# A change to a kernel

A Trainium2 kernel in raw Bass. Each change is traced through the code before it is run; then its result is given, and at the end why.

## The inputs

From the reference program:

~~~python
D_MODEL = 1024
BATCH = 1
SEQ = 512
DEPTH = 1
MEM_LEN = 256
RET_HEADS = 4
RET_HEAD_DIM = 128
RET_WIDTH = RET_HEADS * RET_HEAD_DIM
DIFF_HEADS = 4
DIFF_HALF_DIM = 64
DIFF_V_DIM = 2 * DIFF_HALF_DIM
DIFF_WIDTH = DIFF_HEADS * DIFF_V_DIM
MIX_WIDTH = RET_WIDTH + DIFF_WIDTH
IN_COLS = 4 * RET_WIDTH + 3 * DIFF_WIDTH
MEM_HEADS = 4
MEM_HEAD_DIM = D_MODEL // MEM_HEADS
D_FF = 2816
CHUNK = 128
Q_BLOCK = 128
EPS = 1e-6
NEG_BIG = -1e30
NEG_INF = -1e30
BIG = 1e30
NSA_HEADS = 16
NSA_GROUPS = 4
NSA_HPG = NSA_HEADS // NSA_GROUPS
NSA_DH = 64
NSA_SCALE = NSA_DH ** -0.5
CMP_BLOCK = 32
CMP_STRIDE = 16
CMP_HIDDEN = 128
SEL_BLOCK = 64
SEL_TOPK = 16
N_LOCAL_FORCED = 2
WINDOW = 512
SEL_QBLOCK = 32
WIN_QBLOCK = 128
ML_HEADS = 4
ML_DH = 128
ML_CHUNK = 64
CONV_WIDTH = 4
MEM_DH = 128
MEM_SCALE = MEM_DH ** -0.5
D_FF_2 = -(-8 * D_MODEL // (3 * 256)) * 256
N_BRANCH = 3
NSA_Q = NSA_HEADS * NSA_DH
NSA_KV = NSA_GROUPS * NSA_DH
ML_W = ML_HEADS * ML_DH
def setup_inputs(seed=0):
    out = dict(first_inputs(seed))
    for name, value in second_inputs(seed + 1).items():
        if name != "x":
            out[name + "_2"] = value
    return out
def setup_inputs(seed=0):
    import zlib
    import numpy as np
    out = dict(_drawn_inputs(seed))
    spreads = {}
    factors = {'norm_ffn1': 3.304,
     'ret_norm': 5.545,
     'diff_q_norm': 4.184,
     'diff_k_norm': 4.155,
     'diff_norm': 3.497,
     'norm_mem_q': 8.0,
     'norm_mem_kv': 8.0,
     'mem_q_norm': 8.0,
     'mem_k_norm': 8.0,
     'norm_ffn2': 6.054,
     'cmp_pe_k_2': 64.0,
     'ml_conv_b_2': 28.545,
     'g_mem_2': 5.377,
     'cmp_w1_k_2': 5.018,
     'cmp_w2_k_2': 5.064,
     'cmp_pe_v_2': 8.0,
     'ml_head_g_2': 8.0}
    for name, (base, spread) in spreads.items():
        noise = np.random.default_rng([zlib.crc32(name.encode()), seed]).standard_normal(out[name].shape)
        drawn = base * np.exp(spread * noise) if base else spread * noise
        out[name] = __import__('jax').numpy.asarray(drawn.astype(out[name].dtype))
    for name, factor in factors.items():
        out[name] = (out[name] * factor).astype(out[name].dtype)
    return out
~~~

## The kernel

This version passes the check below. Parts that the changes do not touch are left out, as marked.

~~~python
from contextlib import ExitStack, contextmanager
import numpy as np
import concourse.bass as bass
from concourse import mybir
F32 = mybir.dt.float32
F32R = mybir.dt.float32r
ACT = mybir.ActivationFunctionType
ALU = mybir.AluOpType
AX = mybir.AxisListType
P = 128
D = 1024
T = 512
M = 256
KD = D // P
# ... lines 15 to 21 left out
CMP_L, CMP_S, CMP_N = 32, 16, 31
GATE_COLS = 56
GROUPS = 4
LAM_INIT = 0.2
SLOTS = 6
RING = 4
# ... lines 28 to 35 left out
G_FFN1, G_MIX, G_MEMQ, G_MEMKV, G_FFN2, G_OUT, G_PRE2, G_MEM2, G_POST2, G_PREF2, G_POSTF2 = range(0, 88, 8)
# ... lines 37 to 52 left out
NORM = dict(stats=1, free3=1, rcp=1, roots=1, spreads=1, h32s=KD, hhis=KD, hlos=KD)
RAW = dict(stats=1, free3=1, rcp=1, roots=1, spreads=1, hhis=KD, hlos=KD)
QUERY_RAW = dict(stats=1, free3=1, hhis=KD, hlos=KD)
START = dict(squares=KD, gsums=KD - 2)
# ... lines 57 to 63 stand in the diff
PAIR_REST = dict(panels=4, products=16, highs=14, splits=8, vlows=6, vsums=6, diffs=2, seeds=2, snaps=4, joined=4,
                 silus=2, hiddens=2, gmade=2, free0=1, free1=1, free2=1, free4=1, free5=1, free6=1,
                 hgains=KD, tsums=4, thighs=4, tlows=4)
DOWN = len(CHUNKS) * KD
LONGER = (KD, 3 * KD)
TAIL = 4
FFN_DOWN = dict(products=DOWN, splits=DOWN, highs=DOWN, hhis=KF, hlos=KF, squares=KD, sums=KD - 1,
                longer=len(LONGER), **{f"free{b}": 1 for b in range(8)})
OUT_X = dict(products=8, splits=8, highs=8, hhis=KD, hlos=KD, xs=8, squares=8, sums=8)
OUT_Z = dict(products=8, splits=8, highs=8, hhis=KD, hlos=KD, free0=4, free1=4, squares=KD, sums=KD - 1)
ADD_Z = dict(stats=1, free3=1, free7=1, rcp=1, roots=1, spreads=1, dve=KD, xs=KD, squares=KD)
ADD_Z_LAST = dict(stats=1, free3=1, free7=1, rcp=1, roots=1, spreads=1, dve=KD, xs=KD)
MEM_NORM = dict(msums=1, stats=1, free3=1, rcp=1, rinv=1, mems=1)
MIX = dict(products=36, splits=36, highs=36, free0=8, free1=8, free2=7, free3=2, free4=25, free5=25, free6=18, free7=8,
# ... lines 78 to 84 left out
MEMA = dict(products=16, splits=16, highs=16, free0=4, free1=4, free2=4, free4=4, free5=4, free6=8, free7=4, stats=4,
            spreads=4, sqs=8, rcp=4, rinv=4, normed=4, scores=8, negmax=8, dve=20, probs=8, turned=8, outs=8, hhis=KD,
            hlos=KD, plows=3, xs=8, squares=KD, sums=KD - 1, cleared=1)
CMP = dict(products=4, splits=4, highs=4, free0=2, free1=2, dve=1, acts=2, stats=2, free3=2, turned=2, free6=2)
STEPS = 16 * GROUPS
QUARTERS = STEPS // 4
NSA = dict(products=16, splits=16, highs=16, free0=7, free1=9, free2=9, qkhighs=3 * GROUPS, free3=STEPS + 1, free4=STEPS + 1,
           free5=STEPS, free6=STEPS + 1, free7=2 * GROUPS, twins=GROUPS, cscores=GROUPS, cmps=GROUPS, cexps=GROUPS,
# ... lines 93 to 108 left out
def panels_finished(s):
    made = 3 * 24 + sum(sum(woven_records(a)) for a in range(5, s))
# ... lines 111 to 140 left out
    def at(self, name, more=0):
        value = self.base.get(name, 0) + more
        if self.turn is not None and self.events.get(name, 0):
            value = self.turn * self.events[name] + value
        return value
# ... lines 146 to 148 left out
        for slot, k in slot_loads(events):
# ... lines 150 to 158 left out
def build(nc, xT, memT, mem2T, par, con, tab, headtab, w8, w7, w4, gatew, cmpw1, cmpw2, outT):
    with ExitStack() as ctx:
# ... lines 161 to 166 left out
        bank = [ctx.enter_context(nc.psum_tensor(f"bank{b}", [P, 512], F32)) for b in range(8)]
        x = sb("x", KD, T)
        hhi, hlo = sbr("hhi", KD, T), sbr("hlo", KD, T)
# ... lines 170 to 178 left out
        slot = [sb(f"slot{s}", KD, P) for s in range(RING)]
        slot += [hid[:, t:t + 2, :].rearrange("p a (b c) -> p (a b) c", c=P) for t in (16, 20)]
        parts = [sbr(f"parts{s}", 2, KD, P) for s in range(2)]
# ... lines 182 to 195 left out
        PT, PT_r = twofold("PT", TT, T)
# ... lines 197 to 241 left out
        memory_parts = (hid_r[:, 16:20, :].rearrange("p (c a) (b n) -> p c (a b) n", c=2, n=P), parts[0], parts[1])
        mem_high, mem_low = (hid_r[:, 4 * c:4 * c + 4, :].rearrange("p a (b m) -> p (a b) m", b=2) for c in range(2))
        merge_parts = (parts[0], parts[1], parts[0], quarter, parts[1], quarter)
# ... lines 245 to 250 left out
                    hid_r[:, 20, :], hid_r[:, 13, :]]
        mix_low = [hid_r[:, k, :] for k in range(KD)]
        third = PT_r[:, :, :].rearrange("p (c a) (b n) -> p c (a b) n", c=2, n=P)
# ... lines 254 to 259 stand in the diff
            return a.rearrange("p (b t) -> p b t", t=HT)
        t_sum = [quarters(hid[:, a:a + 2, :]) for a in (16, 18, 20, 6)]
        t_high = [quarters(PT_r[:, 0:2, :]), quarters(qs_r[:, :, :]), quarters(o_r[:, :, :]), hhi[:, 0:HK, HT:T]]
        t_low = [quarters(PT_r[:, 2:4, :]), quarters(ks_r[:, :, :]),
                 (flat_quarters(vs_r[:, :]), flat_quarters(silu_r[:, 2, :])), hlo[:, 0:HK, HT:T]]
        w_parts = [tuple(parts[s // 2][:, c, HK * (s % 2):HK * (s % 2) + HK, :] for c in range(2)) for s in range(4)]
# ... lines 266 to 308 left out
        products = sem("panel_products")
# ... lines 310 to 323 left out
        hlos = sem("h_low_parts")
# ... lines 325 to 347 left out
        highs = sem("panel_high_parts")
        splits = sem("panels_split")
# ... lines 350 to 353 left out
        silus = sem("gates_activated")
        msteps = sem("memory_square_steps")
        gscaled = sem("gates_scaled_by_the_norm")
# ... lines 357 to 526 left out
        def _(pool):
# ... lines 528 to 542 left out
            def split(nth, j, product=None, kt=KD, load=1, halves=False, pieces=1, pair=None):
                if product != "act":
                    pool.wait_ge(loaded[j], 16 * n.at(f"loads{j}", load))
                    pool.wait_ge(products, n.at("products", product))
                pair = parts[nth % 2] if pair is None else pair
                w, (high, low) = slot[j][:, 0:kt, :], (pair[:, c, 0:kt, :] for c in range(2))
                if product != "act":
                    pool.tensor_tensor(high, w, nought.unsqueeze(2).to_broadcast([P, KD, P]), ALU.add).then_inc(highs, 1)
                pool.wait_ge(highs, n.at("highs", nth + 1))
                if halves:
                    pool.tensor_tensor(low[:, 0:4, :], w[:, 0:4, :], high[:, 0:4, :].bitcast(F32),
                                       ALU.subtract).then_inc(longer, 1)
                    w, high, low = w[:, 4:kt, :], high[:, 4:kt, :], low[:, 4:kt, :]
                step = kt // pieces
                for at in range(0, kt - step, step):
                    some = slice(at, at + step)
                    pool.tensor_tensor(low[:, some, :], w[:, some, :], high[:, some, :].bitcast(F32), ALU.subtract)
                if pieces > 1:
                    w, high, low = (t[:, kt - step:kt, :] for t in (w, high, low))
                pool.tensor_tensor(low, w, high.bitcast(F32), ALU.subtract).then_inc(splits, 1)
            def split_turns(turns, events, panels, last=None, between=None):
                with n.turns(pool, turns, events) as i:
                    for nth, j in enumerate(panels):
                        split(nth, j, "act" if last is None else last[nth] if nth < 2 else panels[nth - 2] + 1)
                        if nth == 1 and between is not None:
                            between(i)
            def cleared_before_turns():
                clear_sum(0)
# ... lines 571 to 577 stand in the diff
                high, low = w_parts[s]
                pool.wait_ge(highs, n.at("highs", made))
                pool.tensor_tensor(low, source, high.bitcast(F32), ALU.subtract).then_inc(splits, 1)
            def difference(u, later=0):
# ... lines 582 to 585 left out
            def first_lows(u, last=False, later=0, ahead=0):
                used = LAST_SLOT if last else STEP_SLOT
                w1, w3, k = slot[2 * u], slot[2 * u + 1], 7 * u
                made = 2 + 14 * later
                quarter_low(made + k + 2 - ahead, used[k + 1], w1[:, HK:KD, :])
                pool.wait_ge(diffs, n.at("diffs", u + 1 + 2 * later))
                quarter_low(made + k + 3, used[k + 2], w3[:, 0:HK, :])
                if not (last and u):
                    quarter_low(made + k + 4, used[k + 3], slot[2 - 2 * u][:, 0:HK, :])
                quarter_low(made + k + (4 if last and u else 5), used[k + 4], w3[:, HK:KD, :])
            def pair_lows():
                quarter_low(2, 0, slot[0][:, 0:HK, :])
                difference(0)
                first_lows(0, ahead=1)
                with n.turns(pool, PAIRS, PAIR_TURN):
                    difference(1)
                    first_lows(1)
                    difference(0, 1)
                    first_lows(0, later=1)
# ... lines 605 to 616 stand in the diff
                    n.past(MEM_NORM)
                for q in range(DOWN):
                    if q == 2:
                        cleared_before_turns()
                    split(q, q % RING, "act", CHUNKS[q // KD], halves=q in LONGER)
                    if q >= DOWN - 6:
                        add_square(q - DOWN + 6, q % 2)
                if begin is not None:
                    begin(0, n.at("highs", DOWN))
                add_square(6, 0)
                n.past(FFN_DOWN)
# ... lines 628 to 701 left out
            for p in range(16):
                if p == 2:
                    pool.wait_ge(probs, probs_made)
                split(p, p % RING, "act" if p >= 6 else p - 1, load=1 + p // RING, pieces=2 if p >= 6 else 1)
            n.past(ML)
            n.past(ML_NORM)
            for p in range(HEADS):
                split(p, p, p - 1)
            n.past(MEM2)
            with n.turns(pool, KD, MERGE):
                for q in range(6):
                    kt = (8, 8, 8, 4, 8, 4)[q]
                    high, low = (merge_parts[q][:, c, 0:kt, :] for c in range(2))
                    pool.wait_ge(highs, n.at("highs", q + 1))
                    pool.tensor_tensor(low, slot[q][:, 0:kt, :], high.bitcast(F32), ALU.subtract).then_inc(splits, 1)
            out_product(OUT_Z)
            ffn_split(0, n.at("highs"))
# ... lines 719 to 725 stand in the diff
        @block.tensor
        def _(pe):
            n = Counts()
            def panel(j, out, moving, stationary_tokens=False, k0=0, ks_=KD, start=True, stop=True, load=1):
                pe.wait_ge(loaded[j], 16 * n.at(f"loads{j}", load))
# ... lines 731 to 734 left out
                                           start=(k == 0), stop=(k == ks_ - 1))
                else:
                    for k in range(ks_):
                        mm = pe.matmul(out, slot[j][:, k, :], moving[:, k0 + k, :],
# ... lines 739 to 746 stand in the diff
                else:
                    pe.wait_ge(splits, n.at("splits", nth + 1))
                if stationary_tokens:
                    for t in range(TT):
                        tokens = slice(t * P, (t + 1) * P)
                        if t >= 1 and between is not None:
                            between(t)
                        for k in range(KD):
                            pe.matmul(out(t), mhi[:, k, tokens], high[:, k, :], start=(k == 0), stop=False)
                            pe.matmul(out(t), mhi[:, k, tokens], low[:, k, :], start=False, stop=False)
                            mm = pe.matmul(out(t), mlo[:, k, tokens], high[:, k, :], start=False, stop=(k == KD - 1))
                else:
                    for k in range(kt):
                        if ready is not None:
                            pe.wait_ge(hhis, ready - kt + k + 1)
                        if halves is not None and k == 4:
                            pe.wait_ge(splits, n.at("splits", nth + 1))
                        pe.matmul(out, high[:, k, :], mhi[:, k, :], start=(start and k == 0), stop=False)
                        pe.matmul(out, low[:, k, :], mhi[:, k, :], start=False, stop=False)
                    for k in range(kt):
                        if ready is not None:
                            pe.wait_ge(hlos, ready - kt + k + 1)
                        mm = pe.matmul(out, high[:, k, :], mlo[:, k, :], start=False, stop=(stop and k == kt - 1))
                        if between is not None:
                            between(k)
                mm.then_inc(products, 1)
            def emptied(b, more=0):
                pe.wait_ge(free[b], n.at(f"free{b}", more))
# ... lines 775 to 784 left out
            def norm_columns(summed=None, emptied_at=None):
# ... lines 786 to 789 left out
                pe.wait_ge(free[3], n.at("free3") if emptied_at is None else emptied_at)
# ... lines 791 to 831 left out
            def raw_low(nth, a=0, b=KD):
                for k in range(a, b):
                    pe.wait_ge(hlos, n.at("hlos", k + 1))
                    mm = pe.matmul(bank[nth][:, :], parts[nth][:, 0, k, :], hlo[:, k, :], start=False, stop=(k == KD - 1))
                if b == KD:
                    mm.then_inc(products, 1)
# ... lines 838 to 845 left out
            def memory_turn():
# ... lines 847 to 853 left out
                raw_low(1)
            def branches_turn():
# ... lines 856 to 864 left out
                    if k == KD - 1:
                        mm.then_inc(stats, 1)
                emptied(3)
# ... lines 868 to 886 stand in the diff
                emptied(7)
                for t in range(TT):
                    mm = pe.transpose(bank[7][:, t * P:(t + 1) * P], root_ms[:, t:t + 1].to_broadcast([P, P]), ident)
# ... lines 890 to 906 left out
            def next_first(u, s, made, split_made, more, done=1):
                a, _, _ = own_bank[u]
                pe.wait_ge(highs, n.at("highs", made))
# ... lines 910 to 912 left out
            def next_fifth(u, s, made, low_made, more, done=1):
                _, _, e = own_bank[u]
                pe.wait_ge(highs, n.at("highs", made))
# ... lines 916 to 947 left out
            def pair_products():
# ... lines 949 to 953 left out
                with n.turns(pe, PAIRS, PAIR_TURN):
                    pair(0)
                    pair(1)
# ... lines 957 to 973 stand in the diff
                    memory_norm()
                    n.past(MEM_NORM)
                for c, k in enumerate(CHUNKS):
                    for m in range(KD):
                        if c == 0:
                            emptied(m)
                        h_panel(c * KD + m, bank[m][:, :], ready=None if m else n.at("hlos", sum(CHUNKS[:c + 1])),
                                moving=stores[c % 2], kt=k, start=(c == 0), stop=(c == len(CHUNKS) - 1),
                                halves=LONGER.index(c * KD + m) if c * KD + m in LONGER else None)
                n.past(FFN_DOWN)
# ... lines 984 to 1055 left out
            def values(p, banks, ready=None):
# ... lines 1057 to 1069 left out
                for t in range(TT):
                    tokens = slice(t * P, (t + 1) * P)
                    out = bank[banks[t]][:, :].rearrange("p (h c) -> p h c", h=HEADS)
                    for j in range(2):
                        k = 2 * q + j
                        if ready is not None and t == 0:
                            pe.wait_ge(hlos, ready - KD + k + 1)
# ... lines 1077 to 1152 left out
            halves = blocks64[:, 0:P:64]
# ... lines 1154 to 1232 left out
            def late(p, a, b, low_parts=False):
# ... lines 1234 to 1237 left out
                for t in range(a, b):
                    k = LATE[t]
                    if low_parts:
                        if k < 3:
                            pe.wait_ge(hlos, n.at("hlos", k + 1))
# ... lines 1243 to 1249 left out
            def last_tile(p, k, nth):
# ... lines 1251 to 1254 left out
                pe.wait_ge(hlos, n.at("hlos", 4 if nth == 1 else KD))
# ... lines 1256 to 1281 left out
            def query(p, a, b):
# ... lines 1283 to 1296 left out
                for m in range(a, b):
# ... lines 1298 to 1300 left out
                    elif p == 0:
                        pe.wait_ge(hlos, h_done - KD + k + 1)
# ... lines 1303 to 1341 left out
            def finished(p, a, b, low_parts=False):
# ... lines 1343 to 1346 left out
                for k in range(a, b):
                    if low_parts:
                        if k < 3:
                            pe.wait_ge(hlos, n.at("hlos", k + 1))
# ... lines 1351 to 1532 left out
            def sparse_panel(c, a, b, ahead={}):
# ... lines 1534 to 1536 left out
                if a == 0:
                    pe.wait_ge(splits, n.at("splits", ahead.get("splits", 0) + p + 1))
# ... lines 1539 to 1860 left out
            def merge_panel(q, first=False):
# ... lines 1862 to 1866 left out
                else:
                    k0, kt = ((0, 8), (8, 4), (12, 4))[j]
# ... lines 1869 to 1874 left out
                for k, (mhi, mlo) in enumerate(moving):
                    if first and q % 2:
                        pe.wait_ge(hlos, cat_lows + k0 + k + 1)
# ... lines 1878 to 1882 left out
            with n.turns(pe, KD - 1, MERGE):
                for q in range(6):
                    merge_panel(q)
# ... lines 1886 to 1892 stand in the diff
        def _(act):
            n = Counts()
            act.dma_start(params[:, :], par).then_inc(params_loaded, 16)
# ... lines 1896 to 1925 left out
                copy(rinv[:, :], bank[3][:, :], 3)
            def head_square(k, half, source, read):
                act.wait_ge(stats, n.at("stats", read))
# ... lines 1929 to 1939 stand in the diff
                act.wait_ge(written, count)
                for k in range(KD):
                    act.activation(hhi[:, k, :], source[:, k, :], ACT.Copy).then_inc(hhis, 1)
                for q in range(2, KD):
                    high_part(q, q % RING, q - 1, load=1 + q // RING)
                    square_of(q - 2)
                square_of(KD - 2)
                if following:
                    act.wait_ge(splits, n.at("splits", KD))
# ... lines 1949 to 1954 stand in the diff
                act.wait_ge(xs, n.at("xs", k + 1))
                square(k, k % 2, x[:, k, :])
            def z_square(k):
# ... lines 1958 to 1960 left out
            def raw_tile(k, g):
                act.activation(hhi[:, k, :], x[:, k, :], ACT.Copy, scale=params[:, g + k:g + k + 1]).then_inc(hhis, 1)
            def gained(k, g):
                act.activation(h32[:, k, :], x[:, k, :], ACT.Copy, scale=params[:, g + k:g + k + 1]).then_inc(hgains, 1)
            def token_high(a):
                act.wait_ge(tsums, n.at("tsums", a + 1))
                act.activation(t_high[a], t_sum[a], ACT.Copy).then_inc(thighs, 1)
            def raw_silu(u, b, count):
                act.wait_ge(free[b], n.at(f"free{b}", count))
                act.activation(silu[:, u, :], ex[:, u, :], ACT.Silu).then_inc(silus, 1)
            def quarter_high(s, before, source):
                act.wait_ge(products, n.at("products", before))
                act.activation(w_flat(w_parts[s][0]), source, ACT.Copy).then_inc(highs, 1)
# ... lines 1974 to 1998 left out
            def seed(u, made, more):
                a, b, _ = own_bank[u]
                act.wait_ge(products, n.at("products", made))
                act.wait_ge(free[b], n.at(f"free{b}", more))
                act.activation(bank[b][:, 0:HT], bank[a][:, 0:HT], ACT.Copy).then_inc(seeds, 1)
            def second_sum(u, made):
                act.wait_ge(products, n.at("products", made))
                act.activation(second[u], bank[own_bank[u][1]][:, 0:HT], ACT.Copy).then_inc(snaps, 1)
            def third_taken(u, made):
                act.wait_ge(products, n.at("products", made))
                act.activation(third_sum, bank[own_bank[u][1]][:, 0:HT], ACT.Copy).then_inc(snaps, 1)
            def pair_silu(u):
                act.wait_ge(gmade, n.at("gmade", u + 1))
                act.activation(bank[own_bank[u][2]][:, :], ex[:, u, :], ACT.Silu).then_inc(silus, 1)
            def early_high(k):
                act.activation(tile(stores[0][0], k), tile(hid, k), ACT.Copy).then_inc(hhis, 1)
            def pair_turn(last=False, early=None):
# ... lines 2016 to 2034 left out
                if last:
                    high_part(0, 0, 4 + 7, load=2, kt=CHUNKS[0])
                    high_part(1, 1, 4 + 11, load=2, kt=CHUNKS[0])
                else:
                    seed(0, 4 + 11, 1)
                    for k in range(5):
                        step_high(k, later=1)
                    second_sum(0, 4 + 14 + 1)
# ... lines 2043 to 2063 stand in the diff
                high_part(2, 2, 1)
                raw_silu(0, 0, 1)
                high_part(3, 3, 2)
                n.past(SECOND)
                for a in range(3):
                    token_high(a)
                act.wait_ge(vsums, n.at("vsums", 1))
                act.activation(w_flat(w_parts[4][0]), bank[sum_bank[0][0]][:, :], ACT.Copy).then_inc(highs, 1)
                act.wait_ge(loaded[0], 16 * n.at("loads0", 1))
                quarter_high(0, -1, w_flat(slot[0][:, 0:HK, :]))
                quarter_high(STEP_SLOT[1], -1, w_flat(slot[0][:, HK:KD, :]))
                act.wait_ge(free[4], n.at("free4"))
                act.activation(silu[:, 1, :], ex[:, 1, :], ACT.Silu).then_inc(silus, 1)
                act.wait_ge(products, n.at("products"))
                token_high(3)
                seed(0, 2, 0)
                for k in (0, 2, 3, 4):
                    step_high(k)
                second_sum(0, 4 + 1)
                step_high(5)
                for nth, turns in enumerate(EARLY):
                    with n.turns(act, turns, PAIR_TURN) as i:
                        pair_turn(early=None if nth else i)
                pair_turn(True)
                n.past(PAIR_REST)
# ... lines 2089 to 2101 left out
            def ffn_down(square_of, memory=False, begin=None):
                def hidden_highs(c, since=0, until=None):
                    k0 = sum(CHUNKS[:c])
                    for k in range(since, until or CHUNKS[c]):
                        act.activation(stores[c % 2][0][:, k, :], hid[:, k0 + k, :], ACT.Copy).then_inc(hhis, 1)
                n.past(CLEAR)
                for q in range(2, DOWN):
# ... lines 2109 to 2127 left out
                    if q == 3 * KD and begin is not None:
                        act.wait_ge(hlos, n.at("hlos", sum(CHUNKS[:2])))
                        act.wait_ge(mems, n.at("mems"))
                        act.activation(mem_high, memh[:, :, :], ACT.Copy).then_inc(mem_highs, 1)
# ... lines 2132 to 2142 left out
            def memory_high(p, done, made, more=0):
                if p == 0:
                    act.wait_ge(hlos, n.at("hlos", KF))
                act.wait_ge(loaded[p % RING], 16 * n.at(f"loads{p % RING}", more + 2 + p // RING * 2))
                act.wait_ge(products, done + p - 2)
                act.activation(memory_parts[p % 3][:, 0, :, :], slot[p % RING][:, :, :], ACT.Copy).then_inc(highs, 1)
# ... lines 2149 to 2186 left out
            for k in range(KD):
                act.wait_ge(h32s, n.at("h32s", k + 1))
                act.activation(hhi[:, k, :], h32[:, k, :], ACT.Copy).then_inc(hhis, 1)
# ... lines 2190 to 2244 left out
            def high_tile(k, high=hhi):
                act.activation(high[:, k, :], hid[:, k, :], ACT.Copy).then_inc(hhis, 1)
            def mixed_tile(k):
                act.activation(mix_high[k], hid[:, k, :], ACT.Copy).then_inc(hhis, 1)
# ... lines 2249 to 2320 left out
            act.activation(third[:, 0, :, :], slot[30 % RING][:, :, :], ACT.Copy).then_inc(highs, 1)
# ... lines 2322 to 2342 left out
            act.activation(third[:, 0, :, :], slot[38 % RING][:, :, :], ACT.Copy).then_inc(highs, 1)
# ... lines 2344 to 2353 left out
            def memory_exponentials(h, pair):
                act.wait_ge(negmaxs, n.at("negmax", 2 * h + pair + 1))
                for s in range(2):
                    a = 2 * pair + s
                    made = act.activation(exm[a][:, 0:M], bank[4 + pair][:, s * M:(s + 1) * M], ACT.Exp,
                                          bias=negmax4[:, a:a + 1], accum_out=esum[:, a:a + 1])
                made.then_inc(free[4 + pair], 1)
# ... lines 2361 to 2371 left out
            for h in range(HEADS):
# ... lines 2373 to 2389 left out
                if last:
                    for p in (10, 11):
                        act.wait_ge(loaded[p % RING], 16 * n.at(f"loads{p % RING}", 1 + p // RING))
                        act.activation(cross_parts[p][:, 0, :, :], slot[p % RING][:, :, :], ACT.Copy).then_inc(highs, 1)
# ... lines 2394 to 2402 left out
            for c in range(2):
                act.wait_ge(outs, n.at("outs", 7 + c))
                act.activation(cross_high[:, 6 + c, :], bank[(7, 2)[c]][:, :], ACT.Copy).then_inc(hhis, 1)
# ... lines 2406 to 2428 left out
            for k in range(KD):
                act.wait_ge(h32s, n.at("h32s", k + 1))
                act.activation(hhi[:, k, :], h32[:, k, :], ACT.Copy).then_inc(hhis, 1)
# ... lines 2432 to 2440 left out
            act.activation(gate_high[:, :, :], gate_w[:, :, :], ACT.Copy).then_inc(gate_highs, 1)
# ... lines 2442 to 2450 left out
            def shifted_copies(g):
                for pairs, of, to in ((keys2, slice(0, 64), slice(64, P)), (values2, slice(64, P), slice(0, 64))):
                    act.dma_start(pairs[to, g, 0:CMP_S - 1, :], pairs[of, g, 1:CMP_S, :]).then_inc(shifted, 16)
# ... lines 2454 to 2480 left out
            def query_or_key(c, ahead=0):
                g, p, pair, b = c // 3, c if c < 3 else c + 4, key_or_pair(c), PANEL_BANK[c]
                act.wait_ge(products, n.at("products", ahead + p + 1))
# ... lines 2484 to 2493 left out
            act.activation(pebias[:, 0:1], bank[3][:, bias_at:bias_at + 1], ACT.Copy).then_inc(acts, 1)
# ... lines 2495 to 2497 left out
            act.activation(pebias[:, 1:2], bank[6][:, bias_at:bias_at + 1], ACT.Copy).then_inc(acts, 1)
# ... lines 2499 to 2505 left out
            act.activation(kc_parts[:, :, 0, :], bank[3][:, 0:all_n].rearrange("p (g b) -> p g b", g=GROUPS),
                           ACT.Copy).then_inc(kc_highs, 1)
# ... lines 2508 to 2627 left out
            def merge_high(q, product, load=1):
                kt = (8, 8, 8, 4, 8, 4)[q]
                act.wait_ge(loaded[q], 16 * n.at(f"loads{q}", load))
                act.wait_ge(products, n.at("products", product))
                act.activation(merge_parts[q][:, 0, 0:kt, :], slot[q][:, 0:kt, :], ACT.Copy).then_inc(highs, 1)
            def branch_high(k):
                act.activation(cat_high[k], hid[:, k, :], ACT.Copy).then_inc(hhis, 1)
# ... lines 2635 to 2667 left out
            def merge_turn(first=False, last=False):
                for j in range(3):
# ... lines 2670 to 2675 left out
                    act.wait_ge(free[1], n.at("free1", j) if j < 1 else n.at("free1", j - 1))
                    act.activation(silu[:, j, :], bank[0][:, :], ACT.Sigmoid).then_inc(free[0], 1)
                    if j == 1:
                        merge_high(5, 4)
                        if not last:
                            merge_high(0, 3, load=2)
                    if j == 2 and not last:
                        merge_high(1, 5, load=2)
            merge_turn(first=True)
            n.past(MERGE)
            with n.turns(act, KD - 2, MERGE):
                merge_turn()
            merge_turn(last=True)
            n.past(MERGE)
# ... lines 2690 to 2702 stand in the diff
        @block.vector
        def _(dve):
            n = Counts()
            means = [0]
# ... lines 2707 to 2725 left out
            def low_part(c, k):
# ... lines 2727 to 2729 left out
                dve.tensor_tensor(low, hid[:, at, :], high.bitcast(F32), ALU.subtract).then_inc(hlos, 1)
# ... lines 2731 to 2735 left out
            def early_low(k):
                dve.wait_ge(hhis, n.at("hhis", 1))
                dve.tensor_tensor(tile(stores[0][1], k), tile(hid, k), tile(stores[0][0], k).bitcast(F32),
                                  ALU.subtract).then_inc(hlos, 1)
            def raw_low(k, g, more=0):
                dve.wait_ge(hhis, n.at("hhis", more + k + 1))
                dve.scalar_tensor_tensor(hlo[:, k, :], x[:, k, :], params[:, g + k:g + k + 1], hhi[:, k, :].bitcast(F32),
                                         ALU.mult, ALU.subtract).then_inc(hlos, 1)
# ... lines 2744 to 2751 left out
            def token_low(a):
                dve.wait_ge(thighs, n.at("thighs", a + 1))
                if a == 2:
                    for half in range(2):
                        at = slice(2 * half, 2 * half + 2)
                        made = dve.tensor_tensor(t_low[2][half], t_sum[2][:, at, :], t_high[2][:, at, :].bitcast(F32), ALU.subtract)
                    made.then_inc(tlows, 1)
                else:
                    dve.tensor_tensor(t_low[a], t_sum[a], t_high[a].bitcast(F32), ALU.subtract).then_inc(tlows, 1)
            def raw_gate(u, b, product):
                dve.wait_ge(products, n.at("products", product))
                dve.tensor_tensor(ex[:, u, :], bank[b][:, :], rinv[:, :], ALU.mult).then_inc(free[b], 1)
            def raw_hidden(u, b, at, product, count):
                dve.wait_ge(silus, n.at("silus", count))
                dve.tensor_tensor(silu[:, u, :], silu[:, u, :], rinv[:, :], ALU.mult).then_inc(gscaled, 1)
                dve.wait_ge(gscaled, n.at("gscaled", count))
                dve.wait_ge(products, n.at("products", product))
                dve.tensor_tensor(hid[:, at, :], silu[:, u, :], bank[b][:, :], ALU.mult).then_inc(free[b], 1)
            def weight_sum_1(u, later=0, ahead=0):
                w3 = slot[2 * u + 1]
                dve.wait_ge(loaded[2 * u + 1], 16 * n.at(f"loads{2 * u + 1}", 1 + later + ahead))
# ... lines 2773 to 2775 left out
            def weight_sum_2(u, later=0, ahead=0):
                dve.wait_ge(loaded[2 * u], 16 * n.at(f"loads{2 * u}", 1 + later + ahead))
# ... lines 2778 to 2784 left out
            def sum_low(s, made, b):
                high, low = (w_flat(a) for a in w_parts[s])
                dve.wait_ge(highs, n.at("highs", made))
# ... lines 2788 to 2797 left out
            def gate_second(u, made):
                out = bank[own_bank[u][2]][:, 0:HT]
                dve.wait_ge(products, n.at("products", made))
# ... lines 2801 to 2804 left out
            def pair_hidden(u, k):
                _, b, e = own_bank[u]
                dve.wait_ge(silus, n.at("silus", u + 1))
# ... lines 2808 to 2845 left out
            def ffn_up(loads=None):
                column_mean()
                n.past(RAW)
                if loads:
                    dve.wait_ge(mem_loaded, 16 * loads)
                    dve.memset(ssum[:, 0:M], 0.0).then_inc(msteps, 1)
# ... lines 2852 to 2859 stand in the diff
                raw_gate(0, 0, 1)
                raw_hidden(0, 1, 2, 2, 1)
                weight_sum_1(0, ahead=1)
                for a in range(2):
                    token_low(a)
                sum_low(4, 5, sum_bank[0][0])
                weight_sum_2(0, ahead=1)
                raw_gate(1, 4, 3)
                token_low(2)
                raw_hidden(1, 5, 3, 4, 2)
                n.past(SECOND)
                sum_low(STEP_SLOT[0], 4, sum_bank[0][1])
                token_low(3)
                weight_sum_4(0)
                weight_sum_1(1)
                done = 0
                for nth, turns in enumerate(EARLY):
                    events = {**PAIR_TURN, **(dict(msteps=2) if loads else {}), **({} if nth else dict(hhis=1, hlos=1))}
                    with n.turns(dve, turns, events) as i:
                        pair_turn(i * 2 + (4 + 2 * done), squared=i + done if loads else None, early=None if nth else i)
                    done += turns
                n.past({"hhis": -EARLY[0], "hlos": -EARLY[0]})
                if loads:
                    n.past({"msteps": 1})
                pair_turn(4 + 2 * done, True)
                n.past(PAIR_REST)
# ... lines 2886 to 2912 left out
            def low_parts(source):
                for k in range(KD):
                    dve.wait_ge(hhis, n.at("hhis", k + 1))
                    dve.tensor_tensor(hlo[:, k, :], source[:, k, :], hhi[:, k, :].bitcast(F32),
                                      ALU.subtract).then_inc(hlos, 1)
# ... lines 2918 to 2970 left out
            for k in range(KD):
                dve.wait_ge(hhis, n.at("hhis", k + 1))
                dve.tensor_tensor(hlo[:, k, :], h32[:, k, :], hhi[:, k, :].bitcast(F32), ALU.subtract).then_inc(hlos, 1)
# ... lines 2974 to 3022 left out
            def mixed_low(k, nth, count=1):
                dve.wait_ge(hhis, n.at("hhis", nth))
                dve.tensor_tensor(mix_low[k], hid[:, k, :], mix_high[k].bitcast(F32), ALU.subtract).then_inc(hlos, count)
            def low_tile(k, nth, count=1, high=hhi, low=hlo):
                dve.wait_ge(hhis, n.at("hhis", nth))
                dve.tensor_tensor(low[:, k, :], hid[:, k, :], high[:, k, :].bitcast(F32), ALU.subtract).then_inc(hlos, count)
# ... lines 3029 to 3118 left out
            def memory_probs(h, pair):
# ... lines 3120 to 3123 left out
                for a in (2 * pair, 2 * pair + 1):
                    made = dve.tensor_scalar(exm[a][:, 0:M], exm[a][:, 0:M], rsm[:, a:a + 1], None, ALU.mult)
                made.then_inc(probs, 1)
            for h in range(HEADS):
# ... lines 3128 to 3135 left out
                for c in range(2):
                    dve.wait_ge(free[c], n.at(f"free{c}", h + 1))
                    q = (qs, ks)[h % 2][:, c, :]
                    made = dve.tensor_tensor(q, q, bank[3][:, :], ALU.mult)
                made.then_inc(normed, 1)
# ... lines 3141 to 3166 left out
            for k in range(KD + 2):
                if k < KD:
                    scaled(h32[:, k, :], x[:, k, :], gain[:, k:k + 1]).then_inc(h32s, 1)
                if k >= 2:
                    dve.wait_ge(hhis, n.at("hhis", k - 1))
                    dve.tensor_tensor(hlo[:, k - 2, :], h32[:, k - 2, :], hhi[:, k - 2, :].bitcast(F32),
                                      ALU.subtract).then_inc(hlos, 1)
# ... lines 3174 to 3239 left out
            def compressed_front(g):
# ... lines 3241 to 3243 left out
                halves = [(b, c4[:, t:t + 2, :, 0:CMP_N], add[:, t:t + 2, :],
# ... lines 3245 to 3282 left out
            def sparse_probs(s):
                g, pair, br, row, a = s // 16, s // 8 % 2, s // 4 % 2, s % 4, 2 * s % 4
                dve.wait_ge(exps, n.at("exps", 2 * s + 2))
                made = step(dve.reciprocal(rsm[:, a:a + 2], esum[:, a:a + 2]))
                dve.wait_ge(dves, n.at("dve", made))
# ... lines 3288 to 3316 left out
            def conv(i, c):
# ... lines 3318 to 3321 left out
                for tap in range(4):
                    at = C_HEAD + C_HEADN * i + 4 * c + tap
                    w = params[:, at:at + 1]
                    if tap == 0:
                        made = step(dve.tensor_scalar(y, xp[:, c, 0:T], w, None, ALU.mult))
                    else:
                        dve.wait_ge(dves, n.at("dve", made))
                        made = step(dve.scalar_tensor_tensor(y, xp[:, c, tap:tap + T], w, y, ALU.mult, ALU.add))
# ... lines 3330 to 3392 left out
            for k in range(16):
                dve.wait_ge(hhis, n.at("hhis", k + 1))
                dve.tensor_tensor(cat_low[k], hid[:, k, :], cat_high[k].bitcast(F32), ALU.subtract).then_inc(hlos, 1)
            n.past(CAT)
            with n.turns(dve, KD, MERGE) as i:
                for j in range(3):
                    dve.wait_ge(free[0], n.at("free0", j + 1))
                    dve.wait_ge(products, n.at("products", 2 * j + 2))
                    dve.tensor_tensor(ex[:, j, :], silu[:, j, :], bank[1][:, :], ALU.mult).then_inc(free[1], 1)
                    if j == 1:
                        dve.wait_ge(free[1], n.at("free1", 2))
                        dve.tensor_tensor(sc[:, 0, :], ex[:, 0, :], ex[:, 1, :], ALU.add).then_inc(dves, 1)
                dve.wait_ge(free[1], n.at("free1", 3))
# ... lines 3406 to 3463 left out
def kernel(**inputs):
# ... lines 3465 to 3476 left out
    def ffn(w1, w3, w2, off3=0):
        for f in range(KF):
            w8.extend(_panels(_np, w1, [cols(f * P)]))
            w8.extend(_panels(_np, w3, [cols(off3 + f * P)]))
        k0 = 0
        for k in CHUNKS:
            for m in range(KD):
                {4: w4, 7: w7}[k].extend(_panels(_np, w2, [cols(m * P)], k0 * P, (k0 + k) * P))
            k0 += k
# ... lines 3486 to 3559 left out
~~~

## The check

Each version is built for the chip and then run in the instruction-level simulator with its race detector on. The run must end, and the outputs must be finite and agree with the reference within bounds. A version can fail by a data race, a semaphore race, a deadlock, NaN or inf, wrong values, a read of memory that it has not written, or a refusal by the build. The simulator fills memory that was never written with NaN and refuses most reads of bytes that still belong to an earlier tile. The race detector takes semaphore waits and drains, with what follows from them, as order. Queue order serves between TensorE's matmuls and transposes, except in the row-tile case below; on another engine it does not order a compute instruction's write after an earlier compute instruction's read, whatever the distance. It also counts as data races, when nothing orders them, two engines on one PSUM bank and 32-partition quadrant, reads included; two matmuls from different row tiles of one tiling mode into one bank and quadrant; and two Pool instructions in which different Q7 cores both read or both write the same 16 partitions, the cores being counted from each operand's start partition. A wait on an engine's compute instruction covers its earlier compute instructions. Most reads of SBUF or PSUM bytes last written under another tensor's name are refused, padding included.

## Change 1, to the kernel above

~~~diff
--- before.py
+++ after.py
@@ -57,7 +57,7 @@
 CLEAR = dict(cleared=1)
 DOUBLE = dict(gsquares=KD, gsums=KD - 2)
 PRE2 = dict(stats=1, free3=2, rcp=1, roots=1, spreads=2, h32s=KD, hhis=KD, hlos=KD, xs=KD)
-FFN_UP = dict(products=4, splits=4, highs=4, free0=2, free1=2, silus=2, gscaled=2)
+FFN_UP = dict(products=4, splits=4, highs=4, free0=1, free1=1, free4=1, free5=1, silus=2, gscaled=2)
 SECOND = dict(products=4, splits=4, highs=4, free0=1, free1=1, free4=1, free5=1, silus=2, gscaled=2)
 PAIR_TURN = dict(panels=4, products=14, highs=14, splits=8, vlows=6, vsums=6, diffs=2, seeds=2, snaps=4, joined=4,
                  silus=2, hiddens=2, gmade=2, free0=1, free1=1, free2=1, free4=1, free5=1, free6=1)
@@ -254,6 +254,8 @@
         cat_high = [qs_r[:, 0, :], qs_r[:, 1, :], ks_r[:, 0, :], ks_r[:, 1, :], vs_r[:, :], o_r[:, 0, :], o_r[:, 1, :],
                     var_r[:, :], memt[:, 0, :], memt[:, 1, :], *(PT_r[:, k, :] for k in range(TT)), memt[:, 2, :], memt[:, 3, :]]
         cat_low = [hid_r[:, k, :] for k in range(16)]
+        raw_pairs = (parts[0], parts[1]) * 4
+        raw_pairs_of_branches = (parts[0], third, parts[1], parts[0], third, parts[1], parts[0], parts[1])
         def quarters(a):
             return a.rearrange("p a (b t) -> p (a b) t", t=HT)
         def flat_quarters(a):
@@ -571,7 +573,7 @@
                 n.past(CLEAR)
                 pool.wait_ge(cleared, n.at("cleared"))
             def ffn_split(nth, made):
-                high, low = (parts[nth][:, c, :, :] for c in range(2))
+                high, low = (raw_pairs_of_branches[nth][:, c, :, :] for c in range(2))
                 pool.wait_ge(highs, made + nth + 1)
                 pool.tensor_tensor(low, slot[nth][:, :, :], high.bitcast(F32), ALU.subtract).then_inc(splits, 1)
             def quarter_low(made, s, source):
@@ -605,12 +607,12 @@
                 difference(1)
                 first_lows(1, True)
                 n.past(PAIR_REST)
-            def ffn(memory=False, begin=None):
+            def ffn(memory=False, begin=None, pairs=raw_pairs):
                 for nth in (2, 3):
-                    split(nth, nth, "act")
+                    split(nth, nth, "act", pair=pairs[nth])
                 n.past(FFN_UP)
                 for nth in range(4):
-                    split(nth, nth, "act")
+                    split(nth, nth, "act", pair=pairs[4 + nth])
                 n.past(SECOND)
                 pair_lows()
                 if memory:
@@ -719,7 +721,7 @@
             ffn_split(1, n.at("highs"))
             n.past(ADD_Z)
             n.past(RAW)
-            ffn()
+            ffn(pairs=raw_pairs_of_branches)
             for k in range(TAIL):
                 pool.wait_ge(dves, n.at("dve", k + 1))
                 pool.tensor_tensor(x[:, k, :], x[:, k, :], big8[:, k, :], ALU.add).then_inc(xs, 1)
@@ -739,8 +741,8 @@
                                        start=(start and k == 0), stop=(stop and k == ks_ - 1))
                 mm.then_inc(products, 1)
             def h_panel(nth, out, stationary_tokens=False, ready=None, between=None, moving=(hhi, hlo),
-                        kt=KD, start=True, stop=True, halves=None):
-                high, low = (parts[nth % 2][:, c, :, :] for c in range(2))
+                        kt=KD, start=True, stop=True, halves=None, pair=None):
+                high, low = ((parts[nth % 2] if pair is None else pair)[:, c, :, :] for c in range(2))
                 mhi, mlo = moving
                 if halves is not None:
                     pe.wait_ge(longer, n.at("longer", halves + 1))
@@ -868,19 +870,32 @@
                 for k in range(KD):
                     pe.wait_ge(hhis, n.at("hhis", k + 1))
                     for u in range(2):
-                        high, low = (parts[u][:, c, k, :] for c in range(2))
+                        high, low = (raw_pairs_of_branches[u][:, c, k, :] for c in range(2))
                         pe.matmul(bank[u][:, :], high, hhi[:, k, :], start=(k == 0), stop=False)
                         pe.matmul(bank[u][:, :], low, hhi[:, k, :], start=False, stop=False)
                     if k >= 2:
                         tile_sums(k - 2)
+                def third_panel(a, b):
+                    for k in range(a, b):
+                        pe.matmul(bank[4][:, :], parts[1][:, 0, k, :], hhi[:, k, :], start=(k == 0), stop=False)
+                        pe.matmul(bank[4][:, :], parts[1][:, 1, k, :], hhi[:, k, :], start=False, stop=False)
+                def lows(u, b):
+                    for k in range(KD):
+                        pe.wait_ge(hlos, n.at("hlos", k + 1))
+                        mm = pe.matmul(bank[b][:, :], raw_pairs_of_branches[u][:, 0, k, :], hlo[:, k, :], start=False,
+                                       stop=(k == KD - 1))
+                    mm.then_inc(products, 1)
                 tile_sums(KD - 2)
-                raw_low(0, 0, 4)
+                pe.wait_ge(splits, n.at("splits", 3))
+                emptied(4)
+                third_panel(0, 4)
                 tile_sums(KD - 1)
                 n.past({"squares": ADD_Z["squares"]})
-                raw_low(0, 4, KD)
-                raw_low(1, 0, 4)
+                third_panel(4, KD)
+                lows(0, 0)
+                lows(1, 1)
                 norm_spread()
-                raw_low(1, 4, KD)
+                lows(2, 4)
             def norm_in_bank():
                 norm_columns()
                 pe.wait_ge(roots, n.at("roots", 1))
@@ -957,17 +972,17 @@
                 pair(0, True)
                 pair(1, True)
                 n.past(PAIR_REST)
-            def ffn(first_half, memory=False):
+            def ffn(first_half, memory=False, pairs=raw_pairs):
                 first_half()
                 n.past(RAW)
-                emptied(0, 1)
-                h_panel(2, bank[0][:, :])
-                emptied(1, 1)
-                h_panel(3, bank[1][:, :])
+                for nth, b in ((2, 4), (3, 5)):
+                    if nth == 3 or pairs is raw_pairs:
+                        emptied(b)
+                        h_panel(nth, bank[b][:, :], pair=pairs[nth])
                 n.past(FFN_UP)
                 for nth, b in enumerate((0, 1, 4, 5)):
                     emptied(b)
-                    h_panel(nth, bank[b][:, :])
+                    h_panel(nth, bank[b][:, :], pair=pairs[4 + nth])
                 n.past(SECOND)
                 pair_products()
                 if memory:
@@ -1886,7 +1901,7 @@
             out_product(OUT_Z)
             norm_in_bank()
             n.past({name: ADD_Z[name] for name in ADD_Z if name != "squares"})
-            ffn(branches_turn)
+            ffn(branches_turn, pairs=raw_pairs_of_branches)
             norm_in_bank()
             n.past(ADD_Z_LAST)
         @block.scalar
@@ -1929,11 +1944,11 @@
                 act.activation(sqh[:, half, 0:source.shape[1]], source, ACT.Square).then_inc(sqs, 1)
             def copy(out, source, b, scale=1.0):
                 act.activation(out, source, ACT.Copy, scale=scale).then_inc(free[b], 1)
-            def high_part(nth, j, product, load=1, kt=KD):
+            def high_part(nth, j, product, load=1, kt=KD, pair=None):
                 act.wait_ge(loaded[j], 16 * n.at(f"loads{j}", load))
                 if product is not None:
                     act.wait_ge(products, n.at("products", product))
-                act.activation(parts[nth % 2][:, 0, 0:kt, :], slot[j][:, 0:kt, :], ACT.Copy).then_inc(highs, 1)
+                act.activation((parts[nth % 2] if pair is None else pair)[:, 0, 0:kt, :], slot[j][:, 0:kt, :], ACT.Copy).then_inc(highs, 1)
             def out_product(source, written, count, events, square_of, freed=0, following=False):
                 for q in range(2):
                     high_part(q, q, freed + q)
@@ -1949,6 +1964,7 @@
                     act.wait_ge(loaded[0], 16 * n.at("loads0", 1 + KD // RING))
                     act.wait_ge(products, n.at("products", KD - 1))
                     act.activation(parts[0][:, 0, :, :], slot[0][:, :, :], ACT.Copy).then_inc(highs, 1)
+                    high_part(1, 1, KD - 1, load=1 + KD // RING, pair=third)
                 square_of(KD - 1)
                 n.past(events)
             def x_square(k):
@@ -2043,21 +2059,26 @@
                 pair_silu(1)
                 if not last:
                     step_high(5, later=1)
-            def ffn_up(g):
+            def ffn_up(g, pairs=raw_pairs):
+                ahead = pairs is not raw_pairs
                 root_table()
                 act.wait_ge(rcp, n.at("rcp", 1))
                 act.activation(root_ms[:, 0:4], ms[:, 0:4], ACT.Sqrt).then_inc(roots, 1)
-                high_part(2, 2, 1)
+                if ahead:
+                    high_part(3, 3, 1, pair=pairs[3])
+                else:
+                    high_part(2, 2, 1)
                 act.wait_ge(spreads, n.at("spreads", 1))
                 copy(rinv[:, :], bank[3][:, :], 3)
                 n.past(RAW)
                 raw_silu(0, 0, 1)
-                high_part(3, 3, 2)
+                if not ahead:
+                    high_part(3, 3, 2)
                 for k in range(HK):
                     gained(k, g)
-                high_part(4, 0, 3, load=2)
-                raw_silu(1, 0, 2)
-                high_part(5, 1, 4, load=2)
+                high_part(4, 0, 2 if ahead else 3, load=2, pair=pairs[4])
+                raw_silu(1, 4, 1)
+                high_part(5, 1, 3 if ahead else 4, load=2, pair=pairs[5])
                 n.past(FFN_UP)
                 for k in range(HK, KD):
                     gained(k, g)
@@ -2690,13 +2711,14 @@
             n.past(CLEAR)
             out_product(big8, dves, n.at("dve"), OUT_Z, z_square, freed=-2, following=True)
             column_root_made()
-            high_part(1, 1, 0)
             for k in range(KD):
                 act.wait_ge(xs, n.at("xs", k + 1))
                 raw_tile(k, G_PREF2)
                 act.activation(hid[:, k, :], x[:, k, :], ACT.Square).then_inc(squares, 1)
+                if k == KD - 2:
+                    high_part(2, 2, 0, pair=parts[1])
             n.past(ADD_Z)
-            ffn_up(G_PREF2)
+            ffn_up(G_PREF2, raw_pairs_of_branches)
             ffn_down(z_square_down)
             column_root_made()
             n.past(ADD_Z_LAST)
@@ -2852,8 +2874,8 @@
                 raw_gate(0, 0, 1)
                 raw_hidden(0, 1, 0, 2, 1)
                 token_sum(0)
-                raw_gate(1, 0, 3)
-                raw_hidden(1, 1, 1, 4, 2)
+                raw_gate(1, 4, 3)
+                raw_hidden(1, 5, 1, 4, 2)
                 n.past(FFN_UP)
                 for a in range(1, 4):
                     token_sum(a)
~~~

### Trace

1. The hunks in order.
   - FFN_UP: free0 and free1 drop from 2 to 1; free4=1 and free5=1 are added.
   - New lists `raw_pairs` (parts[0], parts[1] four times) and `raw_pairs_of_branches` = (p0, third, p1, p0, third, p1, p0, p1). `third` lies in PT_r.
   - Pool: `ffn_split` and `ffn` take their pairs from those lists.
   - PE: `h_panel` gains `pair`. `branches_turn` runs panel 1 from `third` and adds panel 2 into bank 4. `ffn` puts panels 2 and 3 into banks 4 and 5.
   - ACT: `high_part` gains `pair`. `out_product(following)` adds `high_part(1, ..., third)`. `ffn_up` is reordered. The last block moves a high part to k == KD-2, into parts[1].
   - DVE: `raw_gate(1, 4, 3)` and `raw_hidden(1, 5, ...)`.

2. Order of ACT `highs` in the branch case. After OUT_Z (8 counted) come panel 0 into parts[0], panel 1 into `third`, panel 2 into parts[1] at k=6, then panel 3 into parts[0], panel 4 (slot 0, load 2) into `third`, panel 5 into parts[1]. Pool's order is `ffn_split(0)`, `ffn_split(1)`, then `ffn` with nth 2 and 3, then 4 and 5 as nth 0 and 1 of SECOND, then 6 and 7. Relative to the base after OUT_Z, Pool waits highs+1 to +4, then +5 and so on. The counts agree.

3. ACT's new `high_part(1, 1, KD - 1, load=1 + KD // RING, pair=third)`, before n.past(OUT_Z). KD//RING = 2, so it waits for loads1 = base+3. In OUT_Z slot 1 holds panels 1 and 5, loads 1 and 2, so load 3 is raw panel 1. The old call stood after n.past(events) with load=1, which is the same value. Products KD-1 = 7 means panels 0 to 6 are finished; slot 1's data is panel 5's successor. The load does not depend on this wait.

4. Who last used `third` = PT_r before this write? In MERGE, cat_high[10..13] are PT_r[:, k, :], read by merge matmuls in every turn. OUT_Z products=7 comes after all merge products on the PE queue, so those reads are covered. Does `third` also alias big8 or z? PT stands under its own name through `twofold`. Is `hid` affected? No.

5. Do PT's readers later include t_high[0] = quarters(PT_r[:, 0:2]) and t_low[0] = PT_r[:, 2:4]? `third[:, c]` is the pair (c a) of PT rows with p=128 and b=4, so c=0 is PT rows 0:2 and c=1 rows 2:4. token_high(0) is ACT writing PT_r[0:2] after n.past(SECOND). The readers of `third` are panels 1 and 4, and panel 4 is nth 0 of SECOND, product 1 of SECOND. ACT's `token_high(0)` waits only for tsums ≥ 1. Does that wait cover the PE read of panel 4?

6. The DVE chain for tsums 1. `token_sum(0)` comes after raw_hidden(0) and before raw_gate(1), so tsums=1 only implies products 2 of FFN_UP. ACT's own earlier waits must be followed. In `ffn_up` after n.past(FFN_UP), lines: gained, `high_part(2, 2, 1)`, `raw_silu(0, 0, 1)`, `high_part(3, 3, 2)`, n.past(SECOND), token highs. `high_part(2, 2, 1)` waits for products SECOND+1, which is panel 4's product. `high_part(3,3,2)` waits for SECOND+2. Panel 4's matmuls are finished before `token_high(0)`. Pool's subtract into `third` low is earlier still, since PE waited for splits. Closed for t_high.

7. t_low[0], DVE `token_low(0)`: it waits for thighs 1, made by ACT after those waits. Closed transitively.

8. The next writes to each pair on ACT in branch mode.
   - Panel 3 into parts[0], `high_part(3, 3, 1)`: panel 0's reader is product 1 (`lows(0, 0)`), waited for.
   - Panel 4 into `third`, product 2: panel 1's reader is `lows(1, 1)`, product 2.
   - Panel 5 into parts[1], product 3: panel 2's reader is `lows(2, 4)`, product 3.
   - Panel 6 (SECOND nth 2) into parts[0] by `high_part(2, 2, 1)`. nth%2=0 gives parts[0], and pairs[6]=parts[0]. Its former reader is panel 3, product 4 of FFN_UP; SECOND+1 lies beyond it.
   - Panel 7 into parts[1] at SECOND+2: panel 5's reader is SECOND product 2.
   All match.

9. Panel 2 into parts[1] at k=6, `high_part(2, 2, 0, pair=parts[1])`, products base 0 after OUT_Z. The last OUT_Z panel 7 used parts[1] and base+0 covers it. The load is slot 2 load 1. Is nought or Pool also reading parts[1]? Pool's panel 7 split preceded that product. What does slot 1's refill wait for? The DMA queue's refill waits sit in left-out lines; a panels/splits count is likely and cannot be read here.

10. Non-branch mode: pairs[4]=parts[0], pairs[5]=parts[1], and `high_part(4, 0, 3)` is unchanged. PE panels 2 and 3 go to banks 4 and 5 with `emptied(b)` at more=0. DVE raw_gate(1, 4, 3) increments free[4] and raw_hidden(1, 5) increments free[5]. ACT raw_silu(1, 4, 1) waits for free4 = base+1. FFN_UP then advances each of free0, 1, 4, 5 by one, and SECOND waits at base. Counts agree. `emptied(4)` before the first use waits for every earlier bank 4 release.

11. Branch PE: `pe.wait_ge(splits, n.at("splits", 3))` stands in branches_turn, where n is past OUT_Z, so splits base+3 is panel 2. Pool reaches it in `ffn` after n.past(RAW) with `split(2, 2, "act", pair=parts[1])`, where highs is n.at("highs", 3). RAW and ADD_Z hold no highs. It needs ACT's highs 3, issued after the k=6 tile, which needs xs 7. Does Pool's path or xs depend on PE? xs comes from DVE adding z with the norm done earlier (norm_in_bank). ACT loop k=7 needs xs 8. No cycle with PE's stats for the raw norm: the PE wait comes after `tile_sums(KD-2)`.

12. Does PE's wait for splits 3 race with ACT's wait on PE? high_part(2,...,0) needs products base only. `tile_sums(KD - 1)` follows third_panel(0, 4) and feeds the stats; ACT reaches those later. No cycle. hhis: third_panel reads hhi tiles 0..7 after the loop waited for all eight. Squares use `hid`, and hlos are waited for.

13. Removing raw_low(0, 0, 4) and the like: memory_turn still uses raw_low with parts[0/1]; intact. `lows` waits for hlos k+1, which DVE makes from hhis. Bank 3 `norm_spread` after lows(1): ACT's `high_part(3, 3, 1)` waits for product 1, before spreads. PE's norm_spread needs roots, given by ACT earlier. Fine.

14. bank[4] tenancy in branches: is bank 4 touched by z_down or by `norm_in_bank`? That uses banks 3 and 7. OUT_Z frees only banks 0 and 1; out_product's bank list shows free0=4, free1=4. Bank 4's last users, the memory scores of MEM2 after the sparse and ML work, are far back and `emptied(4)` counts their releases. MERGE reads banks 0 and 1.

15. PE `n.past(RAW)` and products: branches_turn now makes 3 and `ffn` makes the fourth (panel 3 in bank 5), total 4. Bank 5 `emptied(5)` at base. `h_panel(3, pair=parts[0])` waits for splits base+4, as `n.at("splits", nth + 1)`. In SECOND, splits nth+1 = 1..4 with pairs[4+nth]. Good.

16. DMA refills of slots: slot 1 load for raw panel 1 is issued after the product of OUT_Z panel 5, when Pool and ACT have finished reading it. No new read outlives a split. Panel 4's ACT read of slot 0 is still before its split.

17. Pool split of `third`: `ffn_split(1, ...)` writes third[:, 1] after highs base+2, following ACT's product-7 wait. PT rows 2:4 were read by merge matmuls (cat_high[12..13]) and, before them, by DVE for `cat_low`, so they are covered. Names: PT_r against PT. `third` was already written as PT_r, and t_high reads PT_r. The first FFN pass never touches `third`. Shape [P, 2, 8, 128] fits the `[:, c, k, :]` indexing. ACT and Pool writes of F32R follow the same form as at slot 30.

18. Weighing: counts, banks and buffers agree. The riskiest new access is the early ACT write of `third` over PT, closed by the wait for products KD-1 of OUT_Z. Next is token_high(0) over `third`, closed by `high_part(2, 2, 1)` and `high_part(3, 3, 2)`. The left-out refill lines and any unseen reader of PT remain. The forecast is that the run ends with right values.

Verdict before the run: it passes the check (chance of passing: 80 in 100).

### Result

The version read memory that it had not written, or went out of bounds.

~~~text
RuntimeError: Attempt to read data for sbuf tensor PT_r (id: 42) accessed memory that's uninitialized
~~~

## Trying a fix

The message names a read of `PT_r` before any write; it gives no engine or line. `third` is a view of `PT_r`. The change made the shared helper `ffn_split` take `raw_pairs_of_branches[nth]`, so `ffn_split(1, ...)` reads `third[:, 0]` in every pass that uses the helper. Only the branch pass has ACT fill `third` first, in `out_product(..., following=True)`. The other passes read panel 1 from `parts[1]`, as `memory_turn` with `raw_low(1)` does. Their Pool calls stand in left-out lines; likely the first runs before `token_high(0)` first writes `PT_r`. Step 17's claim that the first pass never touches `third` is therefore the likely error. The helper needs its pass's list: `raw_pairs` by default, the branch list only at the printed branch call. Panel 0 uses `parts[0]` in both lists.

~~~diff
--- before.py
+++ after.py
@@ -573,6 +573,6 @@
                 n.past(CLEAR)
                 pool.wait_ge(cleared, n.at("cleared"))
-            def ffn_split(nth, made):
-                high, low = (raw_pairs_of_branches[nth][:, c, :, :] for c in range(2))
+            def ffn_split(nth, made, pairs=raw_pairs):
+                high, low = (pairs[nth][:, c, :, :] for c in range(2))
                 pool.wait_ge(highs, made + nth + 1)
                 pool.tensor_tensor(low, slot[nth][:, :, :], high.bitcast(F32), ALU.subtract).then_inc(splits, 1)
@@ -719,5 +719,5 @@
             out_product(OUT_Z)
             ffn_split(0, n.at("highs"))
-            ffn_split(1, n.at("highs"))
+            ffn_split(1, n.at("highs"), raw_pairs_of_branches)
             n.past(ADD_Z)
             n.past(RAW)
~~~

With the default list, the other passes again subtract the high part in `parts[1]` and write the low part there, where their matmuls read it. The branch pass keeps `third`, written by ACT before Pool's wait for the second high part. No count or allocation changes. The remaining risk is a second fault hidden behind the early stop, in the branch pass's reuse of `PT_r` or in banks 4 and 5; the printed waits appear to cover both. Chance of passing: 85 in 100.

The patched version passed the check.

The run confirms that the helper's pair was the fault and that the branch pass works with `third`; it was not run on a chip. The patch cures the fault and gives up nothing of the change. "Only the branch pass has ACT fill `third` first" holds for raw panels: ACT also fills it from `slot[30 % RING]`. The other callers and the order before `token_high(0)` were guesses at left-out lines. The pass shows that another caller exists, since the patch leaves the buffers of the two printed calls as they were.

## Why change 1 failed

Before the change the helper's `parts[nth]` was the pair that the raw passes wrote and multiplied. Waiting on `highs` orders the work but does not choose the buffer. A chip would be harmed too: from the code, the low part would come from stale bytes, while the other passes' matmuls, whose lines are partly left out, would most likely read an old low half of `parts[1]` (not run).

The trace in hindsight. Step 17 went wrong: "The first FFN pass never touches `third`." Step 13 looked at the other side, "memory_turn still uses raw_low with parts[0/1]; intact", and did not compare it with the helper's new pair. Step 10 checked the default mode for panels 2 to 5 and skipped panels 0 and 1. Step 1 had already blurred the point: it says that `ffn_split` and `ffn` take their pairs from "those lists", but `ffn_split` indexed only `raw_pairs_of_branches`. Step 18's "counts, banks and buffers agree" is therefore false for the buffers.

The printed code hints at another caller. Pool's `ffn` begins with `for nth in (2, 3)`, yet PE's `h_panel(2, ...)` waits for `splits` base+3, so two raw panels have to be split before it. The calls that split them in the other passes are in left-out lines. At nth 0 both lists name `parts[0]`, so the call that fails is one for panel 1, which is left out too. With `pairs=raw_pairs` as the default elsewhere and no such parameter on `ffn_split`, the mismatch at nth 1 was visible.

Step 16 also described a slot refill from lines not printed, where step 9 had said that they cannot be read, and step 14 named bank 4's earlier users without quoting any release.

To carry over. When one stage gets its own buffer list, check every helper that indexes the list: each call must use the buffer that the list of its own pass names, for example through a parameter with the old default. Otherwise a caller in another pass uses buffers that its own pass's writers do not fill.
